# A change to a kernel

A Trainium2 kernel in raw Bass for eight cores. Each change is traced through the code before it is run; then its result is given, and at the end why.

## The inputs

From the reference program:

~~~python
D_MODEL = 1024
BATCH = 16
SEQ = 256
DEPTH = 2
DEC_BATCH = 8
DEC_SEQ = 1024
PAST_LEN = 512
GRID_W = 64
N_MIXERS = 2
N_ATTN_LAYERS = (DEPTH + 1) // 2
N_RET_LAYERS = DEPTH // 2
N_HEADS = 8
N_KV_HEADS = 2
HEAD_DIM = D_MODEL // N_HEADS
GROUP = N_HEADS // N_KV_HEADS
ROPE_BASE = 10000.0
Q_BLOCK = 128
RET_HEADS = 4
RET_DK = D_MODEL // RET_HEADS
RET_DV = D_MODEL // RET_HEADS
RET_CHUNK = 128
D_FF = 4 * D_MODEL
EPS = 1e-6
kernel_name = 'hybrid_flow_gqa_retention_prefix_step'
def setup_inputs(seed: int = 0) -> dict:
    key = jax.random.key(seed)
    ks = jax.random.split(key, 24)
    f32 = jnp.float32
    D = D_MODEL
    qkv_w = (N_HEADS + 2 * N_KV_HEADS) * HEAD_DIM
    ret_w = 2 * RET_HEADS * RET_DK + 2 * RET_HEADS * RET_DV
    gamma = 1.0 - 2.0 ** (-5.0 - jnp.arange(RET_HEADS, dtype=f32))
    base_logit = jnp.log(gamma) - jnp.log1p(-gamma)
    return {
        'x_prompt': jax.random.normal(ks[0], (BATCH, SEQ, D), f32),
        'x_sample': jax.random.normal(ks[1], (DEC_BATCH, DEC_SEQ, D), f32),
        'cache_k': jax.random.normal(ks[2], (DEC_BATCH, N_ATTN_LAYERS, PAST_LEN, N_KV_HEADS, HEAD_DIM), f32),
        'cache_v': jax.random.normal(ks[3], (DEC_BATCH, N_ATTN_LAYERS, PAST_LEN, N_KV_HEADS, HEAD_DIM), f32),
        'state_ret': 2.0 * jax.random.normal(ks[4], (DEC_BATCH, N_RET_LAYERS, 2, RET_HEADS, RET_DK, RET_DV), f32),
        'c': jax.random.normal(ks[5], (DEC_BATCH, D), f32),
        'c_ctx': jax.random.normal(ks[6], (D,), f32),
        'w_mod': 0.5 * D ** -0.5 * jax.random.normal(ks[7], (DEPTH, D, 6 * D), f32),
        'b_mod': 0.02 * jax.random.normal(ks[8], (DEPTH, 6 * D), f32),
        'norm_g': 1.0 + 0.02 * jax.random.normal(ks[9], (DEPTH, 2, D), f32),
        'attn_w_qkv': D ** -0.5 * jax.random.normal(ks[10], (N_ATTN_LAYERS, D, qkv_w), f32),
        'attn_q_norm': 1.0 + 0.02 * jax.random.normal(ks[11], (N_ATTN_LAYERS, HEAD_DIM), f32),
        'attn_k_norm': 1.0 + 0.02 * jax.random.normal(ks[12], (N_ATTN_LAYERS, HEAD_DIM), f32),
        'attn_w_o': D ** -0.5 * jax.random.normal(ks[13], (N_ATTN_LAYERS, N_HEADS * HEAD_DIM, D), f32),
        'ret_w_qkvg': D ** -0.5 * jax.random.normal(ks[14], (N_RET_LAYERS, D, ret_w), f32),
        'ret_decay_logit': base_logit[None, None, :] + 0.1 * jax.random.normal(ks[15], (N_RET_LAYERS, 2, RET_HEADS), f32),
        'ret_gn_w': 1.0 + 0.02 * jax.random.normal(ks[16], (N_RET_LAYERS, RET_HEADS * RET_DV), f32),
        'ret_w_o': (RET_HEADS * RET_DV) ** -0.5 * jax.random.normal(ks[17], (N_RET_LAYERS, RET_HEADS * RET_DV, D), f32),
        'mlp_w1': D ** -0.5 * jax.random.normal(ks[18], (DEPTH, D, D_FF), f32),
        'mlp_w2': D_FF ** -0.5 * jax.random.normal(ks[19], (DEPTH, D_FF, D), f32),
        'final_norm_g': 1.0 + 0.02 * jax.random.normal(ks[20], (D,), f32),
    }
~~~

## The kernel

This version passes the check below. Parts that the changes do not touch are left out, as marked.

~~~python
import numpy as np
import concourse.bass as bass
import concourse.mybir as mybir
from concourse.bass_utils import run_bass_kernel_spmd
F32 = mybir.dt.float32
BF16 = mybir.dt.bfloat16
I32 = mybir.dt.int32
AF = mybir.ActivationFunctionType
ALU = mybir.AluOpType
NCORES = 8
D = 1024
NT = 1536
# ... lines 13 to 15 left out
class Buf:
    __slots__ = ("name", "w", "r", "sem", "nd", "excl")
    def __init__(self, name, sem=None):
        self.name = name
        self.excl = False
        self.w = None
        self.r = []
        self.sem = sem
        self.nd = 0
# ... lines 25 to 33 left out
class Sched:
# ... lines 35 to 46 left out
    def dma_buf(self, name):
        sem = self.nc.alloc_semaphore(name=f"dsem_{name}")
        self.sems["d:" + name] = sem
        return Buf(name, sem="d:" + name)
    def _wait(self, e, deps):
        best = {}
        for (k, v) in deps:
            if k == e.name and (e.is_pe or not SAME_ENGINE_SYNC):
                continue
            if best.get(k, 0) < v:
                best[k] = v
        for k, v in best.items():
            if e.seen.get(k, 0) < v:
# ... lines 60 to 74 left out
    def op(self, ename, fn, reads=(), writes=(), inc=True):
# ... lines 76 to 79 left out
        if inc:
# ... lines 81 to 92 left out
    def dma(self, qname, out, in_, reads=(), writes=(), chan=None, arena=True):
        e = self.engs[qname]
        self._wait(e, self._deps(reads, writes))
        cb = chan if chan is not None else (list(writes) + list(reads))[0]
# ... lines 97 to 108 left out
    def wait_tokens(self, ename, toks):
        self._wait(self.engs[ename], toks)
    def snapshot(self):
        toks = list(self.dma_toks)
# ... lines 113 to 120 left out
    def full_barrier(self):
        toks = list(self.dma_toks) + list(self.other_toks)
# ... lines 123 to 128 left out
class Ring:
    def __init__(self, items):
        self.items = list(items)
        self.i = 0
    def next(self):
        x = self.items[self.i % len(self.items)]
        self.i += 1
        return x
class Blk:
    def __init__(self, parts):
        self.parts = parts
        self.slot = None
        self.buf = None
# ... lines 142 to 167 left out
def build(nsteps=None, dbg=False):
    nc = bass.Bass("TRN2", target_bir_lowering=False)
    S = Sched(nc)
# ... lines 171 to 174 left out
    S.add_engine("sp", nc.sync)
# ... lines 176 to 195 left out
    wsl = nc.alloc_sbuf_tensor("wsl", [128, NSLOT, 4096], BF16)
# ... lines 197 to 203 left out
    modT = nc.alloc_sbuf_tensor("modT", [128, 2, 48, 2], F32)
    cst = nc.alloc_sbuf_tensor("cst_sb", [128, 170], F32)
    cTt = cst[:, 0:16].rearrange("p (k n) -> p k n", n=2)
    bmodt = cst[:, 16:112].rearrange("p (l c) -> p l c", l=2)
# ... lines 208 to 213 left out
    scT = nc.alloc_sbuf_tensor("scT", [128, 8, 2], BF16)
# ... lines 215 to 225 left out
    ps = nc.alloc_psum_tensor("ps", [128, 8, 512], F32)
# ... lines 227 to 242 left out
    b_xT = [[Buf(f"xT{k}_{t}") for t in range(3)] for k in range(8)]
    b_hT = [[Buf(f"hT{k}_{t}") for t in range(3)] for k in range(8)]
    b_ps = [Buf(f"ps{i}") for i in range(8)]
    for b in b_ps:
        b.excl = True
    b_sq = [Buf(f"sq{i}") for i in range(4)]
    b_rs = [Buf(f"rs{i}") for i in range(4)]
    b_tm = [Buf(f"tm{i}") for i in range(3)]
    b_const = S.dma_buf("const")
    b_xd = [S.dma_buf(f"xd{t}") for t in range(3)]
    b_PT = S.dma_buf("ptb")
    b_mod = [[Buf(f"mod{l}_{w}") for w in range(6)] for l in range(2)]
    b_gs = [[Buf(f"gs{l}_{w}") for w in range(2)] for l in range(2)]
    b_ret = Buf("rettab")
    b_early = [Buf(f"early{i}") for i in range(3)]
    b_small = [Buf(f"small{i}") for i in range(4)]
    sq_ring = Ring(range(4)); rs_ring = Ring([0]); nrs_ring = Ring([1, 2, 3]); tm_ring = Ring(range(3)); small_ring = Ring(range(4))
    bank_ring = Ring(range(8))
    slot_bufs = [S.dma_buf(f"slot{i}") for i in range(NSLOT)]
    def mm(out, lhsT, rhs, start, stop, r, w, inc=True):
        return S.op("pe", lambda: nc.tensor.matmul(out, lhsT, rhs, start=start, stop=stop), r, w, inc)
    def tr(out, in_, ident, r, w, inc=True):
        return S.op("pe", lambda: nc.tensor.transpose(out, in_, ident), r, w, inc)
# ... lines 266 to 272 left out
    def tt(out, in0, in1, op, r, w, eng="dve"):
        e = nc.vector if eng == "dve" else nc.gpsimd
        return S.op(eng, lambda: e.tensor_tensor(out=out, in0=in0, in1=in1, op=op), r, w)
# ... lines 276 to 299 left out
    free_slots = list(range(NSLOT))
    reserve = [0]
    def prefetch():
        while stream_pos[0] < min(len(stream), hold[0]) and len(free_slots) > reserve[0]:
            b = stream[stream_pos[0]]
            b.slot = free_slots.pop(0)
            b.buf = slot_bufs[b.slot]
            flat = wsl[:, b.slot, :]
            for (vf, src) in b.parts:
                S.dma("pool", vf(flat), src, writes=[b.buf], arena=False)
            stream_pos[0] += 1
    def ensure(blk):
        prefetch()
        assert blk.slot is not None, blk.idx
    def release(blk):
        free_slots.append(blk.slot)
# ... lines 316 to 320 left out
    b_id = Buf("ident")
# ... lines 322 to 330 left out
    def setup_consts():
        S.dma("sp", cst[:], d_cst[:, :], writes=[b_const])
    def setup_silu():
        act(scT[:], cTt, AF.Silu, [b_const], [b_const])
    def setup_pt():
        S.dma("pool", PTb[:], d_PT[:, :], writes=[b_PT], arena=False)
    b_L = Buf("Ltab")
    b_rc = S.dma_buf("rconst")
    b_e = [Buf(f"escr{h}") for h in range(4)]
    def setup_ret_pieces():
# ... lines 341 to 344 left out
        def pA():
            S.dma("sp", rcv, d_rconst[:, :], writes=[b_rc] + [b for _, b in sqx])
            act(Lt[:], dlt, AF.Exp, [b_const], [b_L], scale=-1.0)
            ts(Lt[:], Lt[:], 1.0, None, ALU.add, None, [b_L], [b_L])
            act(Lt[:], Lt[:], AF.Ln, [b_L], [b_L])
            ts(nLt[:], Lt[:], -1.0, None, ALU.mult, None, [b_L], [b_L])
            ts(bB[:], Lt[:, 4:8], -257.0, -2.772588722239781, ALU.mult, ALU.add, [b_L], [b_L])
# ... lines 352 to 355 left out
        def pM(h):
            def g():
                e = f(4352 + h * 1536, 384)
                ts(e, dneg, Lt[:, 4 + h:5 + h], None, ALU.mult, None, [b_L, b_rc], [b_e[h]])
                stt(e, dpos, Lt[:, h:h + 1], e, ALU.mult, ALU.add, [b_L, b_rc, b_e[h]], [b_e[h]])
                act(maskt[:, h, :], e, AF.Exp, [b_e[h], b_id], [b_ret] + b_early, bias=ln16[:, 0:1], scale=-1.0)
            return g
        return [pA, pM(0), pM(1), pM(2), pM(3)]
    def x_dma(t):
        def f():
            S.dma("sp", xT[:, t], d_xT[:, t], writes=[b_xT[kc][t] for kc in range(8)], chan=b_xd[t],
                  arena=False)
        return f
    tiny_q = []
# ... lines 370 to 392 stand in the diff
                    wsc = 1 if hb == 3 else 4
                    for n in range(2):
                        stt(gsT[:, l, wn, :, n], modT[:, l, wsc * 8:wsc * 8 + 8, n], 1.0, ngt[:, l, wn, :], ALU.add, ALU.mult,
                            [b_mod[l][wsc], b_const], [b_gs[l][wn]])
            if spread:
                tiny_q.extend(ops)
                tiny_q.append(fin)
                tiny_q.extend([lambda: None] * 12)
            else:
                for o_ in ops:
                    o_()
                fin()
        return emit
    def sq_any():
# ... lines 407 to 413 left out
    def split_last():
        for k in range(8):
            for dst, src in ((half_x, b_xT[k][2]), (half_h, b_hT[k][2])):
                b = Buf(f"half{k}_{len(dst)}")
                b.w = src.w
                b.r = list(src.r)
                dst.append(b)
    def tile_norm(l, wn, t, sqv=None, c0=0, w=512):
        n = 1 if t < 2 else 0
        wsh = 0 if wn == 0 else 3
        sl = slice(t * 512 + c0, t * 512 + c0 + w)
        cs = slice(c0, c0 + w)
        ru = 0 if c0 else t + 1
        sqs = {}
        xbuf = lambda kc: half_x[kc] if c0 else b_xT[kc][t]
        def sq(kc):
            def f():
                sqs[kc] = (hT[:, kc, sl], half_h[kc] if c0 else b_hT[kc][t]) if sqv is None else sqv()
                act(sqs[kc][0], xT[:, t, kc, cs], AF.Square, [xbuf(kc)], [sqs[kc][1]])
            return f
        def ones():
            bk = bank_ring.next()
            for kc in range(8):
                mm(ps[:, bk, 0:w], onesb[:], sqs[kc][0], kc == 0, kc == 7, [sqs[kc][1], b_id], [b_ps[bk]], inc=(kc == 7))
            act(rsr[:, ru, cs], ps[:, bk, 0:w], AF.Ln, [b_ps[bk], b_id], [b_rs[ru]], bias=epsb[:, 0:1], scale=1.0 / D)
            act(rsr[:, ru, cs], rsr[:, ru, cs], AF.Exp, [b_rs[ru]], [b_rs[ru]], scale=-0.5)
        def xm(kcs):
            def f():
                for kc in kcs:
                    u = tm_ring.next()
                    tt(tmr[:, u, :], xT[:, t, kc, cs], rsr[:, ru, cs], ALU.mult, [b_xT[kc][t], b_rs[ru]], [b_tm[u]])
                    g_ = gsT[:, l, wn, kc, n:n + 1]; sh = modT[:, l, wsh * 8 + kc, n:n + 1]
                    if kc not in ((1, 4, 7) if t == 2 else (3,)):
                        act(hT[:, kc, sl], tmr[:, u, :], AF.Identity, [b_tm[u], b_gs[l][wn], b_mod[l][wsh]], [b_hT[kc][t]], bias=sh, scale=g_)
                    else:
                        ts(hT[:, kc, sl], tmr[:, u, :], g_, sh, ALU.mult, ALU.add, [b_tm[u], b_gs[l][wn], b_mod[l][wsh]], [b_hT[kc][t]])
            return f
        def xf(kcs):
            def f():
                for kc in kcs:
                    x_ = xT[:, t, kc, cs]; xb = xbuf(kc)
                    stt(x_, x_, fngt[:, kc:kc + 1], rsr[:, ru, cs], ALU.mult, ALU.mult, [xb, b_rs[ru], b_const], [xb])
                k0 = kcs[0]
                S.dma("sp", o_yT[:, t, k0:k0 + 2, cs], xT[:, t, k0:k0 + 2, cs], reads=[xbuf(k) for k in kcs], chan=b_xd[t])
# ... lines 458 to 460 left out
    def tile_proj(lhs, rhs, resid, norms, parts=((0, 0, 512), (1, 0, 512), (2, 0, 512))):
        out = []
        prev = []
        for (t, c0, w), nm in zip(parts, norms):
            for oc in range(8):
                def grp(oc=oc, t=t, c0=c0, w=w, nm=nm):
                    bk = bank_ring.next()
                    for c in range(8):
                        la, lb = lhs(c, oc); ra, rb = rhs(c, t)
                        mm(ps[:, bk, 0:w], la, ra[:, c0:c0 + w], c == 0, c == 7, [lb, rb], [b_ps[bk]], inc=(c == 7))
                    resid(oc, t, bk, c0, w)
                    nm[0](oc)()
                out.append(grp)
                if prev and oc >= 1:
                    out.append(prev.pop(0))
            prev = list(nm[1])
        return out, prev
    def mix(groups, extra, start):
        out = []
        ex = list(extra)
        for i, g in enumerate(groups):
            out.append(g)
            if i >= start and ex:
                out.append(ex.pop(0))
        return out + ex
    def proj_ws(blk, nchunk, kcn, slot_view, rhs_fn, rhs_bufs_fn, evac_fn, tiles=(0, 1, 2), after_tile=None):
        ensure(blk)
        sv = slot_view(wsl[:, blk.slot, :])
        def grp(oc, t):
            bk = bank_ring.next()
            for kc in range(kcn):
                mm(ps[:, bk, :], sv[:, kc, oc * 128:(oc + 1) * 128], rhs_fn(kc, t), kc == 0, kc == kcn - 1,
                   [blk.buf] + rhs_bufs_fn(kc, t), [b_ps[bk]], inc=(kc == kcn - 1))
                if tiny_q and kc < kcn - 1:
                    tiny_q.pop(0)()
            evac_fn(oc, t, bk)
        if after_tile is None:
            for oc in range(nchunk):
                for t in tiles:
                    grp(oc, t)
        else:
            pending = None
            for t in tiles:
                for oc in range(nchunk):
                    grp(oc, t)
                    if pending is not None and oc == 1:
# ... lines 507 to 510 left out
        release(blk)
# ... lines 512 to 514 left out
    def attn_alloc():
# ... lines 516 to 527 left out
        A["b_qT"] = [[Buf(f"qT{h}_{t}") for t in range(3)] for h in range(8)]
        A["b_kT"] = [[Buf(f"kT{h}_{r}") for r in range(4)] for h in range(2)]
        A["b_V"] = [Buf(f"V{r}") for r in range(4)]
        A["b_V1"] = Buf("Vone")
        A["b_P"] = [Buf(f"P{u}") for u in range(8)]
        A["b_tab"] = S.dma_buf("atab"); A["b_tabc"] = S.dma_buf("atabc")
        A["b_qn"] = [Buf(f"qn{i}") for i in range(4)]
        A["b_scr"] = [S.dma_buf(f"scr{i}") for i in range(4)]
        A["b_ntm"] = [Buf(f"ntm{i}") for i in range(2)]
        A["b_ckb"] = S.dma_buf("ckb")
        A["b_cvb"] = S.dma_buf("cvb"); A["b_cvc"] = S.dma_buf("cvc"); A["b_V0"] = Buf("V0")
        A["P_ring"] = Ring(list(range(4, 12)) + list(range(4))); A["qn_ring"] = Ring(range(4)); A["t1_ring"] = Ring([(tmr[:, 0, :], b_tm[0]), (tmr[:, 1, :], b_tm[1]), (A["t1c"], Buf("t1c"))])
        A["main_ring"] = Ring([0, 1, 2, 3]); A["aux_ring"] = Ring([4, 5, 6])
        A["ntm_ring"] = Ring([(A["scr"][:, i * 512:(i + 1) * 512], A["b_ntm"][i]) for i in range(2)]
                             + [(maskt[:].rearrange("p a n -> p (a n)")[:, i * 512:(i + 1) * 512], b_early[i]) for i in range(3)])
        A["t2_ring"] = Ring([(tmr[:, 2, :], [b_tm[2]]), (A["P"][:, 4 * 512:6 * 512].bitcast(F32), [A["b_P"][4], A["b_P"][5]])])
        rq2 = A["P"][:, 6 * 512:8 * 512].bitcast(F32)
        A["rq_ring"] = Ring([(rsr[:, 0, :], [b_rs[0]]), (rq2, [A["b_P"][6], A["b_P"][7]]), (A["rq3"], [Buf("rq3")])])
    def attn_vone():
        S.op("pool", lambda: nc.gpsimd.memset(A["V"][:, :, :, 128:130], 1.0), [], [A["b_V1"]])
    def attn_tab():
        S.dma("sp", A["cos"], d_cosA[:, :], writes=[A["b_tabc"]])
        S.dma("sp", A["sin"], d_sinA[:, :], writes=[A["b_tab"]])
# ... lines 551 to 555 left out
    def qk_items(blk, heads, is_k):
        items = []
        gcol = 1 if is_k else 0
        for (oc, hd) in heads:
            for t in range(3):
                st = {}
                sl = tsl(t)
                def s0(oc=oc, t=t, st=st, sl=sl):
                    ensure(blk)
                    sv = v8(wsl[:, blk.slot, :])
                    bk = A["main_ring"].next()
                    st["bk"] = bk
                    for kc in range(8):
                        mm(ps[:, bk, :], sv[:, kc, oc * 128:(oc + 1) * 128], hT[:, kc, sl], kc == 0, kc == 7,
                           [blk.buf, b_hT[kc][t]], [b_ps[bk]], inc=(kc == 7))
                        if tiny_q and kc < 7:
                            tiny_q.pop(0)()
# ... lines 573 to 575 left out
                def s1(st=st):
                    u = st["sq"]
                    b2 = A["aux_ring"].next()
                    mm(ps[:, b2, :], onesb[:], sqr[:, u, :], True, True, [b_sq[u], b_id], [b_ps[b2]])
# ... lines 580 to 583 left out
                def s2(hd=hd, t=t, st=st, sl=sl):
                    bk = st["bk"]
                    rq, rqb = st["rq"]
                    if t < 2:
                        qi = A["qn_ring"].next()
                        st["qn"] = qi
                        stt(A["qn"][:, qi, :], ps[:, bk, :], qknt[:, gcol:gcol + 1], rq, ALU.mult, ALU.mult,
                            [b_ps[bk], b_const] + rqb, [A["b_qn"][qi]])
                    elif not is_k:
                        stt(A["qT"][:, hd, sl], ps[:, bk, :], qknt[:, gcol:gcol + 1], rq, ALU.mult, ALU.mult,
                            [b_ps[bk], b_const] + rqb, [A["b_qT"][hd][2]])
                    else:
                        kn32, kb_ = (maskt[:].rearrange("p a n -> p (a n)")[:, 1024:1536], b_early[2]) if hd else A["t1_ring"].items[2]
                        ub = [kb_]
                        stt(kn32, ps[:, bk, :], qknt[:, 1:2], rq, ALU.mult, ALU.mult, [b_ps[bk], b_const] + rqb, ub)
                        cp("act", A["kT"][:, hd, 1536:2048], kn32, ub, [A["b_kT"][hd][3]])
                        S.dma("sp", o_nkT[hd], kn32, reads=ub, chan=A["b_scr"][hd])
                def s3(t=t, st=st, sl=sl):
# ... lines 602 to 606 left out
                    mm(ps[:, b3, :], PTb[:], A["qn"][:, qi, :], True, True, [A["b_qn"][qi], b_PT], [b_ps[b3]])
                    t1, t1b = A["t1_ring"].next()
                    st["t1"] = (t1, t1b)
                    tt(t1, A["qn"][:, qi, :], A["cos"][:, sl], ALU.mult, [A["b_qn"][qi], A["b_tabc"]], [t1b], eng="pool")
                def s4(hd=hd, t=t, st=st, sl=sl):
# ... lines 612 to 615 left out
                    tt(t2, ps[:, b3, :], A["sin"][:, sl], ALU.mult, [b_ps[b3], A["b_tab"]], t2b)
# ... lines 617 to 620 left out
                    tt(dst, t1, t2, ALU.add, [t1b] + t2b, [db], eng=("pool" if hd % 2 else "dve"))
                items.append([s0, s1, s2, s3, s4, t])
        return items
    def v_group(blk, tc):
        def f():
            ensure(blk)
            sv = v8(wsl[:, blk.slot, :])
# ... lines 628 to 630 left out
            for kc in range(8):
                mm(ps[:, bk, 0:256], hT[:, kc, tc * 128:(tc + 1) * 128], sv[:, kc, 256:512], kc == 0, kc == 7,
                   [blk.buf, b_hT[kc][t]], [b_ps[bk]], inc=(kc == 7))
                if tiny_q and kc < 7:
                    tiny_q.pop(0)()
# ... lines 636 to 640 left out
            if tc == 11:
                S.dma("sp", o_nv.rearrange("(j p) c -> p j c", p=128), nvst, reads=[b_early[0], b_early[1]], chan=A["b_scr"][2])
        return f
    def attention_steps():
        long_ = [dict(h=h, t=t, q0=t * 512, qn=512, kcs=list(range(12))) for t in range(2) for h in range(8)]
        short = [dict(h=h, t=2, q0=1024 + pbi * 256, qn=512, kcs=[12 + 2 * pbi, 13 + 2 * pbi], pair=True) for pbi in range(2) for h in range(0, 8, 2)]
        items = []
        for i, it in enumerate(long_):
            items.append(it)
            if i >= 1 and i % 2 and short:
                items.append(short.pop(0))
            if i == 12 and short:
                items.append(short.pop(0))
        assert not short
# ... lines 655 to 661 stand in the diff
            for j in range(0, len(it["kcs"]), 2):
                micro.append((it, j, it["kcs"][j:j + 2]))
        def kbuf(kvh, kc):
            if kc < 4:
                return A["b_kT"][kvh][0]
            if kc < 12:
                return A["b_kT"][kvh][1 + (kc - 4) // 4]
            return A["b_kT"][kvh][3]
        def vbuf(kc):
            if kc < 4:
                return A["b_V"][0]
            if kc < 12:
                return A["b_V"][1 + (kc - 4) // 4]
            return A["b_V"][3]
        def qview(it):
            h = it["h"]; q0 = it["q0"]
            if it.get("pair"):
                return A["qT"][:, h:h + 2, q0:q0 + 256], [A["b_qT"][h][2], A["b_qT"][h + 1][2]]
            return A["qT"][:, h, q0:q0 + it["qn"]], [A["b_qT"][h][it["t"]]]
        def pv2(ap, it):
            return ap.rearrange("p (a q) -> p a q", a=2) if it.get("pair") else ap
        def att_begin():
            toks = lambda bs: [tk for b in bs for tk in b.r + ([b.w] if b.w else [])]
            A["b_P24"] = list(A["b_P"])
            for i in range(16):
                b = Buf(f"P24_{i}")
                b.r = toks([A["b_tabc"], A["b_tab"]] if i < 8 else A["b_scr"] + A["b_ntm"])
                A["b_P24"].append(b)
        def S_step(it, j, kcs):
            def f():
                h = it["h"]; kvh = h // 4
                bk = s_ring.next()
                qv, qb = qview(it)
                for i, kc in enumerate(kcs):
                    mm(pv2(ps[:, bk + i, :], it), A["kT"][:, kvh, kc * 128:(kc + 1) * 128], qv, True, True, [kbuf(kvh, kc)] + qb, [b_ps[bk + i]])
                    if tiny_q:
                        tiny_q.pop(0)()
                u = A["P_ring"].next()
                it["st"][j] = u
                act(A["P24"][:, u * 1024:(u + 1) * 1024].rearrange("p (b n) -> p b n", b=2), ps[:, bk:bk + 2, :], AF.Exp, [b_ps[bk], b_ps[bk + 1]],
                    [A["b_P24"][2 * u], A["b_P24"][2 * u + 1]], scale=128.0 ** -0.5)
            return f
        def PV_part(it, lo, hi):
            def f():
                kvh = it["h"] // 4
                nk_ = len(it["kcs"])
                for x in range(lo, hi):
                    qc, i = divmod(x, nk_)
                    if qc % 2 == 0 and i == 0:
                        it["acc", qc // 2] = acc_ring.next()
                    ob = it["acc", qc // 2]
                    o0 = (qc % 2) * 129
                    u = it["st"][i - i % 2]
                    kc = it["kcs"][i]
                    p0 = u * 1024 + (i % 2) * 512 + qc * 128
                    mm(ps[:, ob, o0:o0 + 129], A["P24"][:, p0:p0 + 128], A["V"][:, kc, kvh, 0:129], i == 0, i == nk_ - 1,
                       [vbuf(kc), A["b_V0"], A["b_V1"], A["b_P24"][2 * u + i % 2]], [b_ps[ob]], inc=(i == nk_ - 1 or x == hi - 1))
                    if tiny_q and x % 4 == 3:
                        tiny_q.pop(0)()
                    if i == nk_ - 1 and qc % 2 == 1:
                        a = qc // 2
                        if a == 0:
                            it["on"] = A["on_ring"].next()
                        oi = it["on"]
                        ov = ps[:, ob, 0:258].rearrange("p (c n) -> p c n", n=129)
                        su = small_ring.next()
                        rc = smallt[:, su, 0:2]
# ... lines 729 to 735 stand in the diff
                h = it["h"]; q0 = it["q0"]; oi = it["on"]
                ob = it["acc", a]
                pb = ps[:, ob, 384:512].bitcast(BF16)
                for c in range(2):
                    qc = 2 * a + c
                    tr(pb[:, c * 128:(c + 1) * 128], A["qn"][:, oi, qc * 128:(qc + 1) * 128], identb[:], [A["b_on"][oi][a], b_id], [b_ps[ob]], inc=(c == 1))
                if it.get("pair"):
                    dst = hT[:, h + a, q0:q0 + 256]; db = b_hT[h + a][2]
                else:
                    dst = hT[:, h, q0 + a * 256:q0 + (a + 1) * 256]; db = b_hT[h][it["t"]]
                cp("dve", dst, pb, [b_ps[ob]], [db])
            return f
        late = []
        pos = [0]
        def F_due(n):
            def f():
                while late and (n == 0 or late[0][0] <= n):
                    late.pop(0)[1]()
            return f
        A["on_ring"] = Ring(range(2))
        A["b_on"] = [[Buf(f"aon{i}{a}") for a in range(2)] for i in range(2)]
        def on_begin():
            for i in range(2):
                for a in range(2):
                    A["b_on"][i][a].r = list(A["b_qn"][i].r) + ([A["b_qn"][i].w] if A["b_qn"][i].w else [])
        parts = []
        for it in items:
            nk_ = len(it["kcs"])
            for p_ in range(nk_ // 2):
                parts.append(PV_part(it, p_ * 8, p_ * 8 + 8))
        LAG = 6
        out = [att_begin, on_begin]
        n = len(micro)
        for i in range(n + LAG):
            if i < n:
                out.append(S_step(*micro[i]))
            if i >= LAG:
                out.append(F_due(i))
                out.append(lambda i=i: pos.__setitem__(0, i))
                out.append(parts[i - LAG])
        return out, F_due(0)
    def resid_evac(l, wg, oc_base):
        def f(oc, t, bk, c0=0, w=512):
            n = 1 if t < 2 else 0
            o = oc_base + oc
            x_ = xT[:, t, o, c0:c0 + w]
            xb = half_x[o] if c0 else b_xT[o][t]
            stt(x_, ps[:, bk, 0:w], modT[:, l, wg * 8 + o, n:n + 1], x_, ALU.mult, ALU.add, [b_ps[bk], b_mod[l][wg], xb], [xb])
        return f
    M = {}
    def mlp_alloc():
        AR.reset()
        bank_ring.items = list(range(7))
        M["h1"] = AR.bf(8 * 4 * 512).rearrange("p (u k n) -> p u k n", u=8, k=4)
        M["rt"] = AR.f32(4 * 512).rearrange("p (r n) -> p r n", r=4)
        M["b_h1"] = [Buf(f"h1_{u}") for u in range(8)]
        M["b_rt"] = [Buf(f"rt{u}") for u in range(4)]
        M["h1_ring"] = Ring(range(8)); M["rt_ring"] = Ring(range(4))
    def mlp_steps(l, extras, head_tail, norms, parts=None):
        steps = []
        units = {}
        def w1_step(g):
            blk = wblk(d_w1[l, g])
            def start():
                ensure(blk)
                units[g] = [M["h1_ring"].next() for _ in range(3)]
            def grp(oc, t):
                bk = bank_ring.next()
                sv = v8(wsl[:, blk.slot, :])
                for kc in range(8):
                    mm(ps[:, bk, :], sv[:, kc, oc * 128:(oc + 1) * 128], hT[:, kc, tsl(t)], kc == 0, kc == 7, [blk.buf, b_hT[kc][t]], [b_ps[bk]],
                       inc=(kc == 7))
                    if tiny_q and kc < 7:
                        tiny_q.pop(0)()
# ... lines 810 to 812 left out
                tt(M["h1"][:, u, oc, :], M["rt"][:, r, :], M["rt"][:, r, :], ALU.mult, [M["b_rt"][r]], [M["b_h1"][u]])
            def f():
                start()
                for oc in range(4):
                    for t in range(3):
                        grp(oc, t)
                release(blk)
            f.start = start; f.grp = grp; f.release = lambda: release(blk)
            return blk, f
        def w1_entry():
            fs = [w1_step(g)[1] for g in range(2)]
            def f():
                seq = []
                for ts_ in ((0, 1), (2,)):
                    for g in range(2):
                        for t in ts_:
                            for oc in range(4):
                                def one(g=g, t=t, oc=oc):
                                    if t == 0 and oc == 0:
                                        fs[g].start()
                                    fs[g].grp(oc, t)
# ... lines 834 to 841 left out
            ents = [emits(ex.pop(0)) if ex else [] for _ in range(2)]
            return f
        def w2_step(g):
            blk = wblk(d_w2[l, g])
            def f():
                us = units[g]
                proj_ws(blk, 8, 4, lambda fl: fl.rearrange("p (k n) -> p k n", k=4), lambda kc, t: M["h1"][:, us[t], kc, :],
                        lambda kc, t: [M["b_h1"][us[t]]], resid_evac(l, 5, 0))
            return blk, f
        def w2_last():
            blks = [wblk(d_w2[l, 6]), wblk(d_w2[l, 7])]
            def lhs(c, oc):
# ... lines 854 to 856 left out
                return wsl[:, b_.slot, :].rearrange("p (k n) -> p k n", k=4)[:, c % 4, oc * 128:(oc + 1) * 128], b_.buf
# ... lines 858 to 862 left out
        ex = list(extras)
        def pop_extra():
            if ex:
                grp_ = ex.pop(0)
                steps.extend(emits(grp_))
        def emits(grp_):
            return [e_ if callable(e_) else mod_blk(e_[0], e_[1], spread=True) for e_ in (grp_ if isinstance(grp_, list) else [grp_])]
# ... lines 870 to 887 left out
    def steal_slot():
        R["slot"] = free_slots.pop(0)
# ... lines 890 to 895 left out
    def ret_layout():
# ... lines 897 to 915 left out
        R["stage"] = Ring([(rsr[:, 2, :], b_rs[2]), (rsr[:, 3, :], b_rs[3]), (tmr[:, 2, :], b_tm[2])])
        nb = lambda nm, n: [Buf(f"{nm}{i}") for i in range(n)]
# ... lines 918 to 923 left out
        R["b_DF"] = Buf("DF"); R["b_DB"] = Buf("DB")
        R["pair"] = Ring([0, 2]); R["core"] = Ring([6, 7]); R["obank"] = Ring([4, 5])
        R["sc"] = Ring([0, 1]); R["on"] = Ring([(sqr[:, 2, :], b_sq[2]), (sqr[:, 3, :], b_sq[3])] + [(R["onx"][:, i * 512:(i + 1) * 512], Buf(f"on{i}")) for i in range(2)])
    def ret_alloc():
# ... lines 928 to 931 left out
        for x in R["b_qf"] + R["b_qb"]:
            x.r = list(b.r); x.w = b.w
    def ret_rcs():
        S.dma("sp", R["rcs"], d_rcs[:, :], writes=[R["b_rcs"]] + [b for _, b in sqx], chan=R["b_rcs"])
        S.dma("sp", R["rowi"], d_rconst[:, 768:1024], writes=[R["b_rowi"]])
        sm_load(0)
    def sm_load(h):
        for d in range(2):
            S.dma("sp", R["Sm"][:, d].rearrange("p k n -> p (k n)"), d_sr[d, h], writes=[R["b_Sm"][d]])
    def ret_head(h):
# ... lines 942 to 952 left out
        def qk(kind, t):
# ... lines 954 to 960 left out
            def piece(i):
                def f():
                    if i == 0:
                        ensure(blkA)
                        st["pr"] = R["pair"].next()
                    sv = v8(wsl[:, blkA.slot, :])
                    bk = st["pr"] + i
                    for kc in range(8):
                        mm(ps[:, bk, :], sv[:, kc, (oc0 + i) * 128:(oc0 + i + 1) * 128], hT[:, kc, tsl(t)], kc == 0, kc == 7,
                           [blkA.buf, b_hT[kc][t]], [b_ps[bk]], inc=(kc == 7))
# ... lines 971 to 973 left out
            def ev():
# ... lines 975 to 981 left out
                tt(T1, src, R["cos"][:, tsl(t)].unsqueeze(1).broadcast_to([128, 2, 512]), ALU.mult, pb + [R["b_rcs"]], R["b_T1"])
                tt(T2, src, R["sin"][:, tsl(t)].unsqueeze(1).broadcast_to([128, 2, 512]), ALU.mult, pb + [R["b_rcs"]], R["b_T2"])
                tt(dst[:, 0], T1[:, 0], T2[:, 1], ALU.subtract, R["b_T1"] + R["b_T2"], [db])
                tt(dst[:, 1], T1[:, 1], T2[:, 0], ALU.add, R["b_T1"] + R["b_T2"], [db])
                if kind == "q":
                    v4 = lambda ap: ap.rearrange("p k (c n) -> p k c n", n=256)
                    for nm, tb in (("qf", "DF"), ("qb", "DB")):
                        for kk in range(2):
                            tt(R[nm][:, kk, tsl(t)].rearrange("p (c n) -> p c n", n=256), dst[:, kk].rearrange("p (c n) -> p c n", n=256),
                               R[tb].unsqueeze(1).broadcast_to([128, 2, 256]), ALU.mult, [db, R["b_" + tb]], [R["b_" + nm][t]], eng="pool")
            return [piece(0), piece(1)]
        def vv(t):
            st = {}
            dst = R["v"][:, 4 * t:4 * t + 4, :] if t < 2 else R["vP"]
            def piece(i):
                def f():
                    if i == 0:
                        ensure(blkB)
                        st["pr"] = R["pair"].next()
                    sv = v8(wsl[:, blkB.slot, :])
                    bk = st["pr"] + i
                    for j in range(2):
                        tok = t * 512 + (2 * i + j) * 128
                        for kc in range(8):
                            mm(ps[:, bk, j * 256:(j + 1) * 256], hT[:, kc, tok:tok + 128], sv[:, kc, 0:256], kc == 0, kc == 7,
                               [blkB.buf, b_hT[kc][t]], [b_ps[bk]], inc=(kc == 7))
# ... lines 1008 to 1013 left out
        def gg(t):
            st = {}
            def piece(i):
                def f():
                    if i == 0:
                        ensure(blkB)
                        st["pr"] = R["pair"].next()
                    sv = v8(wsl[:, blkB.slot, :])
                    bk = st["pr"] + i
                    for kc in range(8):
                        mm(ps[:, bk, :], sv[:, kc, (2 + i) * 128:(3 + i) * 128], hT[:, kc, tsl(t)], kc == 0, kc == 7,
                           [blkB.buf, b_hT[kc][t]], [b_ps[bk]], inc=(kc == 7))
# ... lines 1026 to 1030 left out
        def kT(t):
            src = R["k"][:, :, tsl(t)] if t < 2 else R["kP"]
            def f():
                bk = R["core"].next()
                pb = ps[:, bk, :].bitcast(BF16)
                for sub in range(4):
                    for kk in range(2):
                        tr(pb[:, (sub * 2 + kk) * 128:(sub * 2 + kk + 1) * 128], src[:, kk, sub * 128:(sub + 1) * 128], identb[:],
                           [R["b_k"][t], b_id], [b_ps[bk]], inc=(sub == 3 and kk == 1))
                pv = pb.rearrange("p (c r n) -> p c r n", c=2, r=2)
                for d in range(2):
# ... lines 1042 to 1046 left out
                    for par in range(2):
                        o0 = 6 * d + 2 * s0[0] + par
                        bb = [R["b_kfb"][6 * d + 2 * x + par] for x in s0]
                        if len(cl) == 2:
                            dst = R["kfb"][:, o0:o0 + 3:2, :]
                            sv_ = pv[:, :, par, :]
                        else:
                            dst = R["kfb"][:, o0, :]
                            sv_ = pv[:, cl[0], par, :]
# ... lines 1056 to 1058 left out
        def upd_mm(d, slot, vsrc, vb):
            bk = R["core"].next()
            for kk in range(2):
                for par in range(2):
                    mm(ps[:, bk, kk * 256:(kk + 1) * 256], R["kfb"][:, 6 * d + 2 * slot + par, kk * 128:(kk + 1) * 128], vsrc[:, par, :],
                       par == 0, par == 1, [R["b_kfb"][6 * d + 2 * slot + par], vb], [b_ps[bk]], inc=(kk == 1 and par == 1))
            return bk
        def upd(i):
            def f():
                for d in range(2):
# ... lines 1069 to 1071 left out
                    pv = ps[:, bk, :].rearrange("p (k n) -> p k n", k=2)
                    stt(R["Sm"][:, d], R["Sm"][:, d], cdt[:, 4 * d + h:4 * d + h + 1], pv, ALU.mult, ALU.add, [b_ps[bk], b_ret, R["b_Sm"][d]],
# ... lines 1074 to 1076 left out
        def updP(s_, d):
            def f():
# ... lines 1079 to 1082 left out
                S.dma("sp", o_ns[s_, d, h], sg, reads=[sgb], chan=R["b_ns"][u])
            return f
        def core(c, t, lat):
# ... lines 1086 to 1092 left out
            def c0():
                bk = R["core"].next()
                for jj in range(2):
                    jh = 1 - jj
                    for kk in range(2):
                        mm(ps[:, bk, jj * 256:(jj + 1) * 256], ks_[:, kk, tok + jh * 128:tok + jh * 128 + 128], qs[:, kk, tok:tok + 256],
                           kk == 0, kk == 1, [R["b_k"][t], R["b_q"][t]], [b_ps[bk]], inc=(jj == 1 and kk == 1))
# ... lines 1100 to 1102 left out
                tt(sqr[:, u, :].rearrange("p (j n) -> p j n", j=2), ps[:, bk, :].rearrange("p (j n) -> p j n", j=2), mv, ALU.mult,
                   [b_ps[bk], b_ret], [b_sq[u]])
            def c1():
# ... lines 1106 to 1109 left out
                for ih in range(2):
                    o_ = ps[:, bk, ih * 256:(ih + 1) * 256]
                    tk = slice(tok + ih * 128, tok + ih * 128 + 128)
                    for jj in range(2):
                        mm(o_, sqr[:, u, jj * 256 + ih * 128:jj * 256 + ih * 128 + 128], vs[:, vc + 1 - jj, :], jj == 0, (not lat) and jj == 1,
                           [b_sq[u], R["b_v"][t]], [b_ps[bk]], inc=((not lat) and jj == 1))
                    if lat:
                        for d, nm in ((0, "qf"), (1, "qb")):
                            for kk in range(2):
                                last = d == 1 and kk == 1
                                mm(o_, R[nm][:, kk, tk], R["snap"][:, d, c, kk, :], False, last, [R["b_" + nm][t], R["b_snap"][d][c]], [b_ps[bk]],
                                   inc=last)
# ... lines 1122 to 1126 left out
                ts(sm[:, 16:18], var, EPS, None, ALU.add, None, [b_small[su]], [b_small[su]], eng="pool")
                tt(sm[:, 16:18], sm[:, 16:18], mhalf[:], ALU.pow, [b_small[su], b_id], [b_small[su]], eng="pool")
                ts(sm[:, 18:20], mean, -1.0, None, ALU.mult, None, [b_small[su]], [b_small[su]], eng="pool")
                tt(sm[:, 20:22], sm[:, 18:20], sm[:, 16:18], ALU.mult, [b_small[su]], [b_small[su]], eng="pool")
# ... lines 1131 to 1138 left out
            def c2():
# ... lines 1140 to 1142 left out
                for dvc in range(2):
                    for ih in range(2):
                        tr(pb[:, dvc * 256 + ih * 128:dvc * 256 + ih * 128 + 128], on[:, ih * 256 + dvc * 128:ih * 256 + dvc * 128 + 128],
                           identb[:], [onb, b_id], [b_ps[bk]], inc=(dvc == 1 and ih == 1))
                gv = R["G"][:, 2 * h:2 * h + 2, gt:gt + 256]
                tt(gv, pb[:, 0:512].rearrange("p (k n) -> p k n", k=2), gv, ALU.mult, [b_ps[bk], R["b_G"][h][t]], [R["b_G"][h][t]])
            return [c0, c1, c1b, c2]
# ... lines 1150 to 1165 left out
        for i in range(4):
            c0, c1, c1b, c2 = core(i, i // 2, True)
            b_ = 15.7 + 1.9 * i
            at(b_, c0); at(b_ + 1.6, c1); at(b_ + 2.9, c1b); at(b_ + 4.4, c2)
        for i in range(2):
            c0, c1, c1b, c2 = core(i, 2, False)
            b_ = 26.2 + 3.9 * i
            at(b_, c0); at(b_ + 2.6, c1); at(b_ + 3.9, c1b); at(b_ + 5.4, c2)
        return items
    def ret_out_steps(norms):
        blkO = [wblk(d_wro[i]) for i in range(2)]
        def sv(c):
            return wsl[:, blkO[c // 4].slot, :].rearrange("p (k n) -> p k n", k=4)[:, c % 4, :]
        def prep(i):
            def f():
                ensure(blkO[i])
                for c in range(4 * i, 4 * i + 4):
                    ts(sv(c), sv(c), gnwt[:, c:c + 1], None, ALU.mult, None, [blkO[i].buf, b_const], [blkO[i].buf])
            return f
        groups, tail = tile_proj(lambda c, oc: (sv(c)[:, oc * 128:(oc + 1) * 128], blkO[c // 4].buf), lambda c, t: (R["G"][:, c, tsl(t)], R["b_G"][c // 2][t]),
# ... lines 1186 to 1188 left out
        items.append((T0 - 1.2, 1, lambda: bank_ring.__setattr__("items", list(range(4)))))
# ... lines 1190 to 1199 left out
    steps = []
# ... lines 1201 to 1210 left out
    def n0_sq(t, kcs, engs):
        def f():
            for kc in kcs:
# ... lines 1214 to 1216 left out
                else:
                    tt(h_, x_, x_, ALU.mult, [b_xT[kc][t]], [b_hT[kc][t]], eng=engs[kc % len(engs)])
        return f
    n0_ru = {}
    def n0_stat(t):
        def f():
            bk = A["aux_ring"].next()
            for kc in range(8):
                mm(ps[:, bk, :], onesb[:], hT[:, kc, tsl(t)], kc == 0, kc == 7, [b_hT[kc][t], b_id], [b_ps[bk]], inc=(kc == 7))
# ... lines 1226 to 1231 left out
    def n0_xr(t, kcs, engs):
        def f():
            for kc in kcs:
# ... lines 1235 to 1242 left out
                tt(q_, xT[:, t, kc, :], rsr[:, ru, :], ALU.mult, [b_xT[kc][t], b_rs[ru]], bb, eng=engs[kc % len(engs)])
        return f
    def n0_md(t, kcs, on_act=False):
        n = 1 if t < 2 else 0
        def f():
            for kc in kcs:
                q_, bb = n0_tm[t, kc]
                g_ = gsT[:, 0, 0, kc, n:n + 1]; sh = modT[:, 0, kc, n:n + 1]
                if on_act or kc % 2 == 0:
                    act(hT[:, kc, tsl(t)], q_, AF.Identity, bb + [b_gs[0][0], b_mod[0][0]], [b_hT[kc][t]], bias=sh, scale=g_)
                else:
                    ts(hT[:, kc, tsl(t)], q_, g_, sh, ALU.mult, ALU.add, bb + [b_gs[0][0], b_mod[0][0]], [b_hT[kc][t]])
        return f
    def attn_hold_off():
        hold[0] = 10 ** 6
        attn_cache()
        prefetch()
    MODB = {hb: mod_blk(0, hb) for hb in (0, 2, 1, 3)}
    bq0 = wblk(d_wqkv[0]); bq1 = wblk(d_wqkv[1]); bkv = wblk(d_wqkv[2])
    def dma_front():
        hold[0] = 7
        setup_consts()
        x_dma(0)()
        setup_pt()
        prefetch()
    def dma_mid():
        S.wait_tokens("sp", [slot_bufs[3].w])
        attn_tab()
# ... lines 1271 to 1277 stand in the diff
    steps.append(attn_alloc)
    steps.append(attn_vone)
    steps.append(dma_mid)
    steps.append(setup_silu)
    steps.append(n0_sq(0, range(8), ("act", "dve", "pool", "dve")))
    steps.append(n0_stat(0))
    steps.append(n0_xr(0, range(8), ("dve", "dve", "pool")))
    for hb in (0, 2, 1, 3):
        steps.append(MODB[hb])
    steps.append(dma_x2)
    steps.append(n0_md(0, range(8)))
    marks['attn_alloc'] = len(steps)
    qitems = qk_items(bq0, [(i, i) for i in range(4)], False) + qk_items(bq1, [(i, 4 + i) for i in range(4)], False) \
        + qk_items(bkv, [(0, 0), (1, 1)], True)
    qitems = sorted(qitems, key=lambda it: it[5])
# ... lines 1293 to 1312 left out
    exq = [mod_blk(0, hb, spread=True) for hb in range(4, 4 + 2)]
    NX.setdefault(8, []).append(attn_hold_off)
    for i, s_ in enumerate((9, 10, 11, 12, 14, 15, 16, 18, 20, 21, 22, 23)):
        NX.setdefault(s_, []).append(v_group(bkv, i))
    for i, e_ in enumerate(exq):
        NX.setdefault((12, 21)[i], []).extend([drain, e_])
    NX.setdefault(23, []).append(rebank)
    NX.setdefault(24, []).append(lambda: release(bq0))
    NX.setdefault(25, []).extend(att[0:2])
    NX.setdefault(28, []).append(lambda: release(bq1))
    NX.setdefault(30, []).append(lambda: release(bkv))
    for i in range(6):
        NX.setdefault(26 + i, []).append(att[2 + i])
    for s_, cur in enumerate(pipeline_steps([(it[0], it[1], it[2], it[4], it[3]) for it in qitems], [0, 1, 2, 4, 3])):
        steps.extend(cur)
        if s_ in NX:
# ... lines 1329 to 1334 stand in the diff
        steps.append(f)
        if ex0 and i % stride == stride - 1:
# ... lines 1337 to 1342 stand in the diff
        sqx.extend([(A["P24"][:, i * 512:(i + 1) * 512], A["b_P24"][i]) for i in range(16)])
        A["sqx_ring"] = Ring(sqx)
    steps.append(sqx_init)
    n01 = [tile_norm(0, 1, t, lambda: A["sqx_ring"].next()) for t in range(3)]
    bwo = [wblk(d_wo[half]) for half in range(2)]
    def wo_lhs(c, oc):
        b_ = bwo[oc // 4]
        if b_.slot is None:
            ensure(b_)
        return v8(wsl[:, b_.slot, :])[:, c, (oc % 4) * 128:(oc % 4 + 1) * 128], b_.buf
    out, tail01 = tile_proj(wo_lhs, lambda c, t: (hT[:, c, tsl(t)], b_hT[c][t]), resid_evac(0, 2, 0), n01)
    steps.append(lambda: bank_ring.__setattr__("i", 0))
    steps.extend(out[:2])
    steps.append(att_last)
# ... lines 1357 to 1364 left out
    extras0 = [[rest.pop(0)], [rest.pop(0)]]
# ... lines 1366 to 1383 left out
    steps.extend([x[2] for x in items])
# ... lines 1385 to 1389 left out
    out, tailF = mlp_steps(1, [(1, 10), (1, 11)], tail11, [tile_norm(None, None, t, None, c0, w) for t, c0, w in fparts], fparts)
# ... lines 1391 to 1441 left out
def kernel(x_prompt, x_sample, cache_k, cache_v, state_ret, c, c_ctx, w_mod, b_mod, norm_g, attn_w_qkv, attn_q_norm,
# ... lines 1443 to 1463 left out
    cst_tail = [f(b_mod).reshape(2, 48, 128).transpose(2, 0, 1).reshape(128, 96), _pl(norm_g).reshape(128, 32), _pl(final_norm_g).reshape(128, 8),
# ... lines 1465 to 1478 left out
    res = run_bass_kernel_spmd(nc, in_maps, core_ids=list(range(NCORES)))
# ... lines 1480 to 1488 left out
~~~

## The check

Each version is built for the chip and then run in the instruction-level simulator with its race detector on. The run must end, and the outputs must be finite and agree with the reference within bounds. A version can fail by a data race, a semaphore race, a deadlock, NaN or inf, wrong values, a read of memory that it has not written, or a refusal by the build. The simulator fills memory that was never written with NaN and refuses most reads of bytes that still belong to an earlier tile.

## Change 1, to the kernel above

~~~diff
--- before.py
+++ after.py
@@ -370,23 +370,33 @@
     def drain():
         while tiny_q:
             tiny_q.pop(0)()
+    b_tiny = []
+    def tiny_in():
+        b = Buf("tiny")
+        b.w = b_ps[7].w
+        b.r = list(b_ps[7].r)
+        b_tiny.append(b)
+    def tiny_out():
+        b = b_tiny.pop()
+        b_ps[7].r = b_ps[7].r + b.r + ([b.w] if b.w else [])
     def mod_blk(l, hb, bank=None, spread=False):
         blk = wblk(d_wmod[l, hb])
         def emit():
             ensure(blk)
             sv = v8(wsl[:, blk.slot, :])
             bk = 7 if spread else (bank_ring.next() if bank is None else bank)
+            m0, mb = (260, b_tiny[0]) if spread and b_tiny else (0, b_ps[bk])
             ops = []
             for oc in range(4):
                 for kc in range(8):
-                    ops.append(lambda oc=oc, kc=kc: mm(ps[:, bk, oc * 2:oc * 2 + 2], sv[:, kc, oc * 128:(oc + 1) * 128], scT[:, kc, :],
-                                                       kc == 0, kc == 7, [blk.buf, b_const], [b_ps[bk]], inc=(kc == 7)))
+                    ops.append(lambda oc=oc, kc=kc: mm(ps[:, bk, m0 + oc * 2:m0 + oc * 2 + 2], sv[:, kc, oc * 128:(oc + 1) * 128], scT[:, kc, :],
+                                                       kc == 0, kc == 7, [blk.buf, b_const], [mb], inc=(kc == 7)))
             def fin():
                 w = hb // 2
                 c0 = hb * 4
-                pv = ps[:, bk, 0:8].rearrange("p (c n) -> p c n", n=2)
+                pv = ps[:, bk, m0:m0 + 8].rearrange("p (c n) -> p c n", n=2)
                 for n in range(2):
-                    tt(modT[:, l, c0:c0 + 4, n], pv[:, :, n], bmodt[:, l, c0:c0 + 4], ALU.add, [b_ps[bk], b_const], [b_mod[l][w]])
+                    tt(modT[:, l, c0:c0 + 4, n], pv[:, :, n], bmodt[:, l, c0:c0 + 4], ALU.add, [mb, b_const], [b_mod[l][w]])
                 release(blk)
                 if hb in (3, 9):
                     wn = 0 if hb == 3 else 1
@@ -655,7 +665,7 @@
         for it, nxt in zip(items, items[1:]):
             it["soon"] = "pair" in nxt
         s_ring = Ring([0, 2])
-        acc_ring = Ring([4, 5, 6])
+        acc_ring = Ring([4, 5, 6, 7])
         micro = []
         for it in items:
             it["st"] = {}
@@ -729,7 +739,7 @@
                         S.op("dve", lambda ov=ov, rc=rc: nc.vector.reciprocal(rc, ov[:, :, 128]), [b_ps[ob]], [b_small[su]])
                         tt(A["qn"][:, oi, a * 256:(a + 1) * 256].rearrange("p (c n) -> p c n", c=2), ov[:, :, 0:128],
                            rc.unsqueeze(2).broadcast_to([128, 2, 128]), ALU.mult, [b_ps[ob], b_small[su]], [A["b_on"][oi][a]])
-                        late.append((pos[0] + (1 if it.get("soon") else 2), F_part(it, a)))
+                        late.append((pos[0] + 2, F_part(it, a)))
             return f
         def F_part(it, a):
             def f():
@@ -1271,7 +1281,7 @@
     def dma_x2():
         S.wait_tokens("sp", [bq0.buf.w])
         x_dma(1)()
-        S.wait_tokens("sp", [bq1.buf.w])
+        S.wait_tokens("sp", [bkv.buf.w])
         x_dma(2)()
     steps.append(dma_front)
     steps.append(setup)
@@ -1329,6 +1339,7 @@
             steps.extend(NX[s_])
     marks['qkv_done'] = len(steps)
     att = att[8:]
+    steps.append(tiny_in)
     ex0 = [mod_blk(0, hb, spread=True) for hb in range(6, 12)] + [mod_blk(1, hb, spread=True) for hb in range(0)]
     stride = max(1, len(att) // 8)
     for i, f in enumerate(att):
@@ -1337,6 +1348,7 @@
             steps.append(ex0.pop(0))
     steps.extend(ex0)
     steps.append(drain)
+    steps.append(tiny_out)
     marks['attn_done'] = len(steps)
     steps.append(snap("s1"))
     def sqx_init():
~~~

### Trace

1. The hunks, in diff order.
 - `tiny_in` / `tiny_out` create and fold back a separate `Buf("tiny")`. It is seeded from `b_ps[7]`.
 - `mod_blk`: when `spread and b_tiny` holds, the output columns move from 0:8 to 260:268 of bank 7, and tracking moves from `b_ps[7]` to `b_tiny[0]`. The `fin` reads move too.
 - `acc_ring` grows from banks 4,5,6 to 4,5,6,7.
 - `late.append` uses `pos[0] + 2` in every case. The `soon` form gave +1.
 - `dma_x2` waits on `bkv.buf.w` before the third x tile, in place of `bq1.buf.w`.
 - `tiny_in` is appended just before the main attention loop, and `tiny_out` after `drain`.

2. The byte layout of bank 7. A bank has 512 fp32 columns. The accumulators use `o0 = (qc % 2) * 129`, so 0:129 and 129:258. The modulation pieces use 260:268. The transposes use `ps[:, ob, 384:512]`. Do any bytes overlap? No: 258 < 260 and 268 < 384. The columns are disjoint, so the question is bank state and ordering.

3. Could the new `dma_x2` wait use a missing token? `stream` begins with four modulation blocks, then `bq0`, `bq1`, `bkv`: seven blocks, and `hold[0] = 7` admits index 6. `slot_bufs[3]` exists, so there are at least four slots. Before the fourth modulation block's `ensure`, three slots have been released, and 4 + 3 = 7 loads can be issued. `bkv.buf.w` therefore exists at `dma_x2`. That load depends on slot releases after the modulation blocks' work, and not on x tile 2. No cycle appears, and this hunk closes.

4. Does `pos + 2` let a bank be reallocated before its transpose? Take a long item with banks 4,5, a pair with 6,7 at part p, and the next long starting at p+1.
 - The first long's last half ends at p-1 and is due at p+1. Its bank 5 is wanted again at p+4.
 - The pair's transposes come due at p+2 in banks 6,7. The next long uses bank 4 at p+1 and bank 5 at p+4, so 6 and 7 stay free past p+2.
 - `on_ring` has two entries. The first long's entry is wanted again when the next long closes its first half at p+3, after p+1.
 The insertion rule puts a long between any two pairs. The delay itself closes with four banks.

5. Which items reach bank 7? Every item calls `acc_ring.next()` twice, so items alternate 4,5 and 6,7. A long item has `nk_ = 12`, 48 matmuls in six parts. Its second half, x = 24 to 47, sits in bank 7 for alternate items. With a pair after most longs the alternation shifts, but at i = 0,1 two longs are adjacent, and the second takes 6,7.

6. How do the small matmuls enter? `PV_part` ends an iteration with `if tiny_q and x % 4 == 3: tiny_q.pop(0)()`. In bank 7 this fires at x = 27, 31, 35, 39, 43, 47. For `qc = 2`, x = 27 is i = 3 and x = 31 is i = 7, both inside an open group. `S_step` adds up to two more pops per step. A block has 32 matmuls, one `fin` and 12 empty entries: 45 pops, about 11 full steps. Six blocks are spread through the loop, and a bank 7 half lasts three parts, so the streams meet repeatedly.

7. What do the start flags do there? A small matmul with `kc == 0` starts a group on bank 7, with 128 stationary columns and hence all four quadrants. The Trainium skill's PSUM page says a first matmul clears the written-bits over the whole 2 KiB bank and written quadrants, not only its columns. If it lands after i = 3 of `qc = 2`, the matmul at i = 4 overwrites columns 0:129, and the contributions of four key chunks, denominator included, are lost. In reverse, the accumulator's `i == 0` matmul at x = 24 or 36 clears columns 260:268 while a small group may be at a middle `kc`, and the modulation sum loses its earlier terms. Disjoint columns do not protect either open group, so on the chip this leads to finite wrong numbers.

8. What orders the engines on the shared bank? Formerly both streams carried `b_ps[7]`. Now small writes carry `mb = b_tiny[0]`, and accumulator writes and reads carry `b_ps[ob]`. These objects share history only at `tiny_in` and `tiny_out`.
 - At x = 47 in bank 7, the final accumulator matmul is followed by a pop, and then the DVE code issues `nc.vector.reciprocal(rc, ov[:, :, 128])` and the multiply over `ov[:, :, 0:128]`. The DVE waits for the accumulator. Later small PE matmuls in bank 7 list only `blk.buf`, `b_const` and `mb`, so the very next of them does not wait for these DVE reads.
 - `F_part` later has `cp("dve", dst, pb, [b_ps[ob]], [db])`, reading 384:512 of bank 7. Small matmuls from following `S_step` pops are likewise unordered against it.
 - `fin` reads 260:268 by DVE under `[mb, b_const]`. A PV matmul into columns 0:258 waits on `b_ps[7]`, which does not know of that read.
 Could another semaphore order all of these? The S matmuls depend on banks 0 to 3 and the Exp. The small matmuls reuse no attention buffer. The printed dependencies supply no edge from the current DVE read to the very next small matmul.

9. Does disjointness make step 8 legal? The Trainium skill's PSUM page says two different engines on one bank and quadrant at the same time collide even at different columns, and that guarding must be by bank and quadrant. Both PE streams and the DVE read span all quadrants. The original marking `b.excl = True` treats each bank as exclusive; `Buf("tiny")` leaves `excl` false. This is an unordered PE write against a DVE read in one bank.

10. Leftovers of the preceding `exq` block in `tiny_q` would still carry `m0 = 0` and `b_ps[7]`, because those were bound at emit. Whether any remain at `tiny_in` depends partly on lines left out, and the verdict does not need them.

11. Weighing. The DMA wait and the delay close. Two faults stand: bank 7 is shared by PE and DVE under two unconnected trackers, and start flags destroy the other stream's open sums. The first would be met during the run, around the first bank 7 evacuation beside queued small matmuls, provided the detector judges by bank. The second gives wrong sums on the chip. The forecast is a PSUM bank conflict first, with wrong values as the close alternative if only bytes are compared.

Verdict before the run: it fails with a data race (chance of passing: 3 in 100).

### Result

The version failed with a data race.

~~~text
PsumBankConflict: PSUM bank conflict (core 0): DVE READ(ps) and the earlier PE WRITE(ps) both use PSUM bank 7, partitions 0-31, and nothing orders them: the earlier instruction is PE instruction #752 and engine DVE is only synchronized with PE instructions through #740.
Prior Instruction I-1648 :  PE Matmult out=[dt.float32@ps_set+3844:[[4096, 128], [1, 2]]] in=[dt.bfloat16@scT_set+2:[[16, 128], [1, 2]], dt.bfloat16@wsl_set+12800:[[16384, 128], [1, 128]]] start_tensor_calc=False stop_tensor_calc=False tile_size=(128, 128) tile_position=(0, 0) 
Current Instruction I-1625 : DVE Reciprocal out=[dt.float32@smallt_set+72:[[96, 128], [1, 2]]] in=[dt.float32@ps_set+3712:[[4096, 128], [129, 2]]]  update:S[sem_dve]++1
~~~

## Trying a fix

Step 8: PE #752 writes column 260 (3844 = 7*512 + 260); the DVE Reciprocal reads from column 128 (3712), synchronized only through #740. `b_tiny` hides the write from `b_ps[7]`. The repair needs bank tracking and step 7's cure: whole small groups, kept outside open bank 7 sums.

~~~diff
--- before.py
+++ after.py
@@ -371,13 +371,4 @@
         while tiny_q:
             tiny_q.pop(0)()
-    b_tiny = []
-    def tiny_in():
-        b = Buf("tiny")
-        b.w = b_ps[7].w
-        b.r = list(b_ps[7].r)
-        b_tiny.append(b)
-    def tiny_out():
-        b = b_tiny.pop()
-        b_ps[7].r = b_ps[7].r + b.r + ([b.w] if b.w else [])
     def mod_blk(l, hb, bank=None, spread=False):
         blk = wblk(d_wmod[l, hb])
@@ -386,10 +377,12 @@
             sv = v8(wsl[:, blk.slot, :])
             bk = 7 if spread else (bank_ring.next() if bank is None else bank)
-            m0, mb = (260, b_tiny[0]) if spread and b_tiny else (0, b_ps[bk])
+            m0, mb = 260 if spread else 0, b_ps[bk]
             ops = []
             for oc in range(4):
-                for kc in range(8):
-                    ops.append(lambda oc=oc, kc=kc: mm(ps[:, bk, m0 + oc * 2:m0 + oc * 2 + 2], sv[:, kc, oc * 128:(oc + 1) * 128], scT[:, kc, :],
-                                                       kc == 0, kc == 7, [blk.buf, b_const], [mb], inc=(kc == 7)))
+                def mgrp(oc=oc):
+                    for kc in range(8):
+                        mm(ps[:, bk, m0 + oc * 2:m0 + oc * 2 + 2], sv[:, kc, oc * 128:(oc + 1) * 128], scT[:, kc, :],
+                           kc == 0, kc == 7, [blk.buf, b_const], [mb], inc=(kc == 7))
+                ops.append(mgrp)
             def fin():
                 w = hb // 2
@@ -667,4 +660,5 @@
         s_ring = Ring([0, 2])
         acc_ring = Ring([4, 5, 6, 7])
+        pv7 = [False]
         micro = []
         for it in items:
@@ -705,5 +699,5 @@
                 for i, kc in enumerate(kcs):
                     mm(pv2(ps[:, bk + i, :], it), A["kT"][:, kvh, kc * 128:(kc + 1) * 128], qv, True, True, [kbuf(kvh, kc)] + qb, [b_ps[bk + i]])
-                    if tiny_q:
+                    if tiny_q and not pv7[0]:
                         tiny_q.pop(0)()
                 u = A["P_ring"].next()
@@ -727,5 +721,6 @@
                     mm(ps[:, ob, o0:o0 + 129], A["P24"][:, p0:p0 + 128], A["V"][:, kc, kvh, 0:129], i == 0, i == nk_ - 1,
                        [vbuf(kc), A["b_V0"], A["b_V1"], A["b_P24"][2 * u + i % 2]], [b_ps[ob]], inc=(i == nk_ - 1 or x == hi - 1))
-                    if tiny_q and x % 4 == 3:
+                    pv7[0] = ob == 7 and i < nk_ - 1
+                    if tiny_q and x % 4 == 3 and not pv7[0]:
                         tiny_q.pop(0)()
                     if i == nk_ - 1 and qc % 2 == 1:
@@ -1340,5 +1335,4 @@
     marks['qkv_done'] = len(steps)
     att = att[8:]
-    steps.append(tiny_in)
     ex0 = [mod_blk(0, hb, spread=True) for hb in range(6, 12)] + [mod_blk(1, hb, spread=True) for hb in range(0)]
     stride = max(1, len(att) // 8)
@@ -1349,5 +1343,4 @@
     steps.extend(ex0)
     steps.append(drain)
-    steps.append(tiny_out)
     marks['attn_done'] = len(steps)
     steps.append(snap("s1"))
~~~

Every bank 7 access now goes through `b_ps[7]`. Each small group issues eight matmuls together and ends with an increment, so no DVE read falls inside it, and `pv7` keeps its start flag out of open sums. Columns 260:268 outlive later groups. A block takes 17 pops instead of 45, so slots are released earlier; left-out prefetch and bank changes are the remaining risk. The fourth bank and later transposes stay, so a pass is likely. Chance of passing: 86 in 100.

The patched version passed the check.

The pass confirms the patch as a whole; no hunk was tested alone, and it was not run on a chip. It cures the fault, keeping the four-bank `acc_ring`, `pos[0] + 2` and the `dma_x2` wait. It gives up interleaving a spread block matmul by matmul, even outside attention, and any pops inside open bank 7 sums. "left-out prefetch" is false: `prefetch()` is printed.

## Why change 1 failed

The deciding rule, from the message and the Trainium skill's PSUM page, is that two engines must be kept apart per bank and quadrant. Before the change, accumulators stayed in banks 4, 5 and 6, and the small matmuls had bank 7 to themselves during attention. A chip is harmed too: the page states that overlapping accesses raise `PSUM_COLLISION` and corrupt colliding reads.

The trace in hindsight. The forecast of the version was right, by the right cause. Step 8's first bullet decided it, with step 9's bank rule. Two statements are false. Step 5: "With a pair after most longs"; pairs follow longs 1, 3, 5, 7, 9, 11, 12 and 13, which is 8 of 16. Step 8: "Formerly both streams carried `b_ps[7]`"; accumulators then used `b_ps[4]` to `b_ps[6]`. Step 9's reading of `b.excl = True` rests on left-out lines. The result settles the condition in step 11: the detector judges by bank. Step 7's loss of open sums through start flags was never run to the outputs on its own. The patched version keeps accumulators in bank 7 and closes that path with whole groups and `pv7`.

To carry over. When a change gives part of a PSUM bank its own tracking object, check every access by another engine to the same bank and quadrants, and every start flag issued while another group there is open; disjoint columns protect neither.
